# A change to a kernel

A Trainium2 kernel in raw Bass. Each change is traced through the code before it is run; then its result is given, and at the end why.

## The inputs

From the reference program:

~~~python
D_MODEL = 1024
BATCH = 1
SEQ = 1024
DEPTH = 1
HEAD_DIM = 64
N_Q_HEADS = D_MODEL // HEAD_DIM
N_KV_HEADS = max(1, N_Q_HEADS // 8)
GROUP = N_Q_HEADS // N_KV_HEADS
WINDOW = 128
ATTN_BLOCK = 128
ROPE_THETA = 500000.0
ROPE_DIM = HEAD_DIM // 4
Q_WIDTH = N_Q_HEADS * HEAD_DIM
KV_WIDTH = N_KV_HEADS * HEAD_DIM
NEG_INF = -1e30
POOL_WINDOWS = (2, 4, 8, 16)
N_POOL_GROUPS = len(POOL_WINDOWS)
POOL_WIDTH = D_MODEL // 2
POOL_GROUP_WIDTH = POOL_WIDTH // N_POOL_GROUPS
IN_WIDTH = Q_WIDTH + 2 * KV_WIDTH + POOL_WIDTH + 2 * D_MODEL
N_EXPERTS = 32
TOP_K = 4
D_FF = D_MODEL
SWIGLU_ALPHA = 1.702
SWIGLU_LIMIT = 7.0
MOE_BLOCK = 128
RMS_EPS = 1e-5
kernel_name = "hybrid_gated_swa_pool_moe"
_drawn_inputs = setup_inputs
def setup_inputs(seed: int = 0) -> dict:
    key = jax.random.key(seed)
    ks = jax.random.split(key, 20)
    L, D = DEPTH, D_MODEL
    nrm = jax.random.normal
    return {
        "x": nrm(ks[0], (BATCH, SEQ, D), jnp.float32),
        "positions": jnp.broadcast_to(jnp.arange(SEQ, dtype=jnp.int32), (BATCH, SEQ)),
        "norm1_g": 1.0 + 0.05 * nrm(ks[1], (L, D), jnp.float32),
        "w_in": nrm(ks[2], (L, D, IN_WIDTH), jnp.float32) * D ** -0.5,
        "b_in": 0.02 * nrm(ks[3], (L, IN_WIDTH), jnp.float32),
        "attn_sinks": nrm(ks[4], (L, N_Q_HEADS), jnp.float32),
        "w_attn_br": nrm(ks[5], (L, Q_WIDTH, D), jnp.float32) * Q_WIDTH ** -0.5,
        "pool_w": nrm(ks[6], (L, N_POOL_GROUPS, POOL_GROUP_WIDTH, POOL_GROUP_WIDTH), jnp.float32) * POOL_GROUP_WIDTH ** -0.5,
        "pool_scale": 1.0 + 0.1 * nrm(ks[7], (L, POOL_WIDTH), jnp.float32),
        "w_pool_br": nrm(ks[8], (L, POOL_WIDTH, D), jnp.float32) * POOL_WIDTH ** -0.5,
        "w_out": nrm(ks[9], (L, D, D), jnp.float32) * D ** -0.5,
        "norm2_g": 1.0 + 0.05 * nrm(ks[10], (L, D), jnp.float32),
        "w_router": nrm(ks[11], (L, D, N_EXPERTS), jnp.float32) * D ** -0.5,
        "b_router": 0.01 * nrm(ks[12], (L, N_EXPERTS), jnp.float32),
        "w_up": nrm(ks[13], (L, N_EXPERTS, D, 2 * D_FF), jnp.float32) * D ** -0.5,
        "b_up": 0.02 * nrm(ks[14], (L, N_EXPERTS, 2 * D_FF), jnp.float32),
        "w_down": nrm(ks[15], (L, N_EXPERTS, D_FF, D), jnp.float32) * D_FF ** -0.5,
        "b_down": 0.02 * nrm(ks[16], (L, N_EXPERTS, D), jnp.float32),
        "normf_g": 1.0 + 0.05 * nrm(ks[17], (D,), jnp.float32),
    }
def setup_inputs(seed=0):
    import zlib
    import numpy as np
    out = dict(_drawn_inputs(seed))
    spreads = {}
    factors = {'attn_sinks': 4.491, 'b_up': 5.541, 'b_down': 6.387}
    for name, (base, spread) in spreads.items():
        noise = np.random.default_rng([zlib.crc32(name.encode()), seed]).standard_normal(out[name].shape)
        drawn = base * np.exp(spread * noise) if base else spread * noise
        out[name] = __import__('jax').numpy.asarray(drawn.astype(out[name].dtype))
    for name, factor in factors.items():
        out[name] = (out[name] * factor).astype(out[name].dtype)
    return out
~~~

## The kernel

This version passes the check below. Parts that the changes do not touch are left out, as marked.

~~~python
from contextlib import ExitStack
import numpy as np
import concourse.bass as bass
from concourse import mybir
F32 = mybir.dt.float32
F32R = mybir.dt.float32r
I32 = mybir.dt.int32
U32 = mybir.dt.uint32
ALU = mybir.AluOpType
ACT = mybir.ActivationFunctionType
AX_X = mybir.AxisListType.X
P = 128
D = 1024
SEQ = 1024
KT = D // P
HALF = 512
TT = HALF // P
HEADS, KVH, HD = 16, 2, 64
ROPE_DIM, ROPE_THETA = HD // 4, 500000.0
PW = D // 2
POOL_WINDOWS = (2, 4, 8, 16)
NG = len(POOL_WINDOWS)
HIST = 16
O_K = HEADS * HD
O_V = O_K + KVH * HD
O_U = O_V + KVH * HD
O_GA = O_U + PW
O_GP = O_GA + D
E, TOPK, DFF = 32, 4, 1024
# ... lines 30 to 36 stand in the diff
NCODES = SEQ * TOPK
MAX_ITEMS = E + NCODES // ITEM
ITEM_ROW = 64
FREE_CODE = 1 << 20
RAW = 4
SPLIT = 2
SLOT = 2048
PROJ_SLOTS = 8
GATE0 = PROJ_SLOTS
OUT0 = GATE0 + 2 * KT
MIX_SLOTS = OUT0 + 4
SPLITS = PROJ_SLOTS + KT
TILES = ["k0", "k1", "v"] + [f"q{i}" for i in range(8)] + [f"u{i}" for i in range(4)]
ROPED = [0, 1] + list(range(3, 11))
UNITS = TT * HEADS // 2
B_Q, B_U, B_GA, B_GP, B_PS, NB = 2, 10, 14, 22, 30, 34
UP_SLOTS, DOWN_SLOTS = 8, 4
ITEM_SLOTS = UP_SLOTS + DOWN_SLOTS
def rope_freqs():
    half = ROPE_DIM // 2
    f = np.power(np.float32(ROPE_THETA), -np.arange(half, dtype=np.float32) * np.float32(2.0 / ROPE_DIM))
    col = np.zeros((P, 1), np.float32)
    for h in range(P // HD):
        for j in range(ROPE_DIM):
            col[h * HD + j, 0] = f[j % half]
    return col
def shape_constants():
    half = ROPE_DIM // 2
    swap = np.zeros((P, P), np.float32)
    for h in range(P // HD):
        for j in range(half):
            swap[h * HD + j + half, h * HD + j] = -1.0
            swap[h * HD + j, h * HD + j + half] = 1.0
# ... lines 70 to 74 left out
    for g, w in enumerate(POOL_WINDOWS):
# ... lines 76 to 84 left out
def cut_pi():
    two_pi, parts = 2 * np.pi, []
    for _ in range(2):
# ... lines 88 to 92 left out
class Steps:
    def __init__(self, eng, sem, base=0):
        self.eng, self.sem, self.base, self.n = eng, sem, base, 0
    def done(self, ins):
# ... lines 97 to 99 left out
    def wait(self, n=None):
        self.eng.wait_ge(self.sem, self.base + (self.n if n is None else n))
    def link(self, ins):
        self.done(ins)
        self.wait()
# ... lines 105 to 107 left out
def decoder_layer(nc, x, positions, norm1_g, w_in, b_in, attn_sinks, w_attn_br, pool_w, pool_scale,
# ... lines 109 to 113 left out
    w_up, w_down = w_up[0], w_down[0]
# ... lines 115 to 119 left out
    with ExitStack() as whole:
        def sb(name, shape, dt=F32, scope=whole):
            return scope.enter_context(nc.sbuf_tensor(name, shape, dt))
        ps = whole.enter_context(nc.psum_tensor("banks", [P, 8, 512], F32))
        keep = {
            "ps": ps,
            "ident": sb("ident", [P, P]),
# ... lines 127 to 139 left out
def mixer(nc, scope, keep, x_rows, positions, norm1_g, w_in, b_in, attn_sinks, w_attn, pool_w,
          pool_scale, w_pool, w_o, norm2_g, w_router, b_router, c_ident, c_before, c_swap, c_masks,
          c_freq, c_fix, x2_dram, h2_dram, slot_dram, item_dram):
    def sb(name, shape, dt=F32):
        return scope.enter_context(nc.sbuf_tensor(name, shape, dt))
    def sem(name):
        return scope.enter_context(nc.semaphore(name))
    ps, ident = keep["ps"], keep["ident"]
    gates, gate_of = keep["gates"], keep["gate_of"]
    item_row, n_items = keep["item_row"], keep["n_items"]
    before = sb("before", [P, P])
# ... lines 151 to 172 left out
    raw = sb("raw_m", [P, RAW, SLOT])
    w_hi, w_lo = sb("w_hi_m", [P, SPLIT, SLOT], F32R), sb("w_lo_m", [P, SPLIT, SLOT], F32R)
# ... lines 175 to 202 left out
    raw_loaded = [sem(f"raw_loaded{r}") for r in range(RAW)]
# ... lines 204 to 207 left out
    hi_done, lo_done = sem("hi_done"), sem("lo_done")
    xt_ready, h_hi_done, h_lo_done = sem("xt_ready"), sem("h_hi_done"), sem("h_lo_done")
# ... lines 210 to 221 left out
    vstep, pstep = sem("vstep"), sem("pstep")
# ... lines 223 to 257 left out
    def raw_arrived(eng, hf, s):
        eng.wait_ge(raw_loaded[s % RAW], hf * per_half[s % RAW] + arrived[s])
    block = scope.enter_context(nc.Block())
    @block.sync
    def _(sp):
        for hf in range(2):
            sp.wait_ge(x2_stored, hf * 16 * TT)
            sp.wait_ge(h2_rows_done, hf * TT)
            for t in range(TT):
                sp.dma_start(xs[:, t, :], x_rows.rearrange("(h t p) n -> h t p n", p=P, t=TT)[hf, t]).then_inc(x_loaded, 16)
            sp.wait_ge(angles, hf)
            sp.dma_start(pos_i[:], positions.rearrange("a (h n) -> a h n", n=HALF)[:, bass.ds(hf, 1), :].rearrange("a h n -> a (h n)").to_broadcast([P, HALF])).then_inc(pos_loaded, 16)
            for s in range(MIX_SLOTS):
                last = s - RAW
                if last < 0:
                    sp.wait_ge(out_ready, hf * 2 * TT)
                elif last in split_slots:
                    sp.wait_ge(lo_done, hf * SPLITS + split_slots.index(last) + 1)
                else:
                    sp.wait_ge(br_ready, hf * KT + (last - GATE0) // 2 + 1)
                for to, src in loads[s]:
                    sp.dma_start(to, src).then_inc(raw_loaded[s % RAW], 16)
        sp.wait_ge(items_done, 1)
        sp.dma_start(item_dram[0:E, :], first_i[0:E, :]).then_inc(items_stored, 16)
        sp.dma_start(item_dram[E:ITEM_ROW, :], extra_i[0:ITEM_ROW - E, :]).then_inc(items_stored, 16)
        sp.wait_ge(items_stored, 32)
        sp.dma_start(item_row[:], item_dram.rearrange("(a i) c -> a (i c)", a=1)).then_inc(items_loaded, 16)
        sp.wait_ge(items_loaded, 16)
    def hi_part(act, hf, si):
        s = split_slots[si]
        raw_arrived(act, hf, s)
        if si >= SPLIT:
            if si - SPLIT < PROJ_SLOTS:
                act.wait_ge(proj_ready, hf * len(TILES) + slot_last[si - SPLIT] + 1)
            else:
                act.wait_ge(gate_mm, hf * 2 * KT + 2 * (si - SPLIT - PROJ_SLOTS) + 2)
        n = 1024 if s == 1 else SLOT
        nc.scalar.activation(w_hi[:, si % SPLIT, 0:n], raw[:, s % RAW, 0:n], ACT.Copy).then_inc(hi_done, 1)
    def lo_part(dve, hf, si):
        s = split_slots[si]
        dve.wait_ge(hi_done, hf * SPLITS + si + 1)
        n = 1024 if s == 1 else SLOT
        nc.vector.tensor_tensor(w_lo[:, si % SPLIT, 0:n], raw[:, s % RAW, 0:n],
                                w_hi[:, si % SPLIT, 0:n].bitcast(F32), ALU.subtract).then_inc(lo_done, 1)
    @block.scalar
    def _(act):
# ... lines 304 to 313 left out
        for at, c0, n in ((B_Q, 0, 8), (B_U, O_U, NG), (B_GA, O_GA, 8), (B_GP, O_GP, 8)):
# ... lines 315 to 317 left out
        for to, src in consts:
            act.dma_start(to, src).then_inc(const_loaded, 16)
# ... lines 320 to 331 left out
        for hf in range(2):
# ... lines 333 to 338 left out
            for kt in range(KT):
                act.wait_ge(xt_ready, hf * 2 * KT + kt + 1)
                nc.scalar.activation(h_hi[:, kt, :], ps[:, kt % 2, :], ACT.Copy).then_inc(h_hi_done, 1)
            for ti, name in enumerate(TILES):
                act.wait_ge(proj_ready, hf * len(TILES) + ti + 1)
                if name != "v":
                    kind, i = name[0], int(name[1:])
                    to, b = {"k": (k[:, i % 2, P:], i), "q": (q[:, i, :], B_Q + i),
# ... lines 347 to 349 left out
                    nc.scalar.activation(to, ps[:, ti % 2, :], ACT.Identity, bias=bias[:, b:b + 1]).then_inc(proj_evac, 1)
# ... lines 351 to 353 left out
            for n in range(UNITS + 2):
                if n < UNITS:
# ... lines 356 to 363 left out
                    nc.scalar.activation(sexp[:, b, :], sdiff[:, b, :], ACT.Exp, scale=HD ** -0.5).then_inc(exp_done, 1)
                if n >= 2:
# ... lines 366 to 368 left out
                    nc.scalar.activation(probs_t[:, n % 2, :], ps[:, (6, 2)[n % 2], :], ACT.Copy).then_inc(pt_evac, 1)
# ... lines 370 to 381 left out
            for kt in range(KT):
                act.wait_ge(xt_ready, hf * 2 * KT + KT + kt + 1)
                nc.scalar.activation(q[:, kt, :], ps[:, kt % 2, :], ACT.Copy).then_inc(h2t_evac, 1)
# ... lines 385 to 388 left out
    def _(pe):
        pe.wait_ge(const_loaded, 16 * N_CONSTS)
        nc.tensor.transpose(ps[:, 0, 0:NB], bias_rows[:], ident[0:NB, 0:NB]).then_inc(bias_t, 1)
        pe.wait_ge(bias_done, 1)
        pe.wait_ge(ready_const, 1)
        def transposes(hf, second):
            for kt in range(KT):
                if second:
                    if kt == 0:
                        pe.wait_ge(h2_rows_done, hf * TT + TT)
                    if kt >= 2:
                        pe.wait_ge(h2t_evac, hf * KT + kt - 1)
                else:
                    if kt == 0:
                        pe.wait_ge(rows_done, hf * TT + TT)
                    if kt >= 2:
                        pe.wait_ge(h_lo_done, hf * KT + kt - 1)
                for t in range(TT):
                    ins = nc.tensor.transpose(ps[:, kt % 2, P * t:P * t + P], rows[:, t, P * kt:P * kt + P], ident[:])
                ins.then_inc(xt_ready, 1)
# ... lines 409 to 415 left out
        for hf in range(2):
            transposes(hf, 0)
            pe.wait_ge(h_lo_done, hf * KT + KT)
            def rope(ri):
                ti = ROPED[ri]
                src = k[:, ti, P:] if ti < 2 else q[:, ti - 3, :]
# ... lines 422 to 424 left out
                nc.tensor.matmul(ps[:, 2 + ri % 2, :], swap[:], src, start=True, stop=True).then_inc(rope_ready, 1)
            roped = 0
            for ti, name in enumerate(TILES):
                s = tile_slot[ti]
                pe.wait_ge(lo_done, hf * SPLITS + s + 1)
# ... lines 430 to 434 left out
                if name == "v":
                    whi = w_hi[:, r, 0:1024].rearrange("p (k n) -> p k n", n=P)
                    wlo = w_lo[:, r, 0:1024].rearrange("p (k n) -> p k n", n=P)
                    for t in range(TT):
                        at = slice(P * t, P * t + P)
                        ins = three_pass(ps[:, ti % 2, at],
                                         [(h_hi[:, kt, at], h_lo[:, kt, at], whi[:, kt, :], wlo[:, kt, :]) for kt in range(KT)])
                else:
                    c = P * (ti - min(t for t, at in tile_slot.items() if at == s))
                    whi, wlo = slot_view(w_hi, r, 256), slot_view(w_lo, r, 256)
# ... lines 445 to 453 left out
            for n in range(UNITS + 3):
                if n < UNITS:
# ... lines 456 to 458 left out
                    for hh in range(2):
                        at = slice(64 * hh, 64 * hh + 64)
# ... lines 461 to 492 left out
            for m in range(KT):
                si = PROJ_SLOTS + m
                bank = 4 * (m % 2)
                pe.wait_ge(lo_done, hf * SPLITS + si + 1)
                if m >= 2:
                    pe.wait_ge(merged_done, hf * KT + m - 1)
                whi, wlo = slot_view(w_hi, si % SPLIT, 256), slot_view(w_lo, si % SPLIT, 256)
                for j in range(2):
                    c = P * j
                    three_pass(ps[:, bank + j, :], [(whi[:, kt, c:c + P], wlo[:, kt, c:c + P], h_hi[:, kt, :], h_lo[:, kt, :])
                                                    for kt in range(KT)]).then_inc(gate_mm, 1)
# ... lines 504 to 534 left out
    def _(pool):
# ... lines 536 to 553 left out
        for hf in range(2):
            st = Steps(pool, pstep, hf * MIX_POOL_STEPS)
            pool.wait_ge(scattered, hf * 16 * TT * TOPK)
            nc.gpsimd.tensor_copy(half_codes[:], codes[:, bass.ds(hf * TT, TT), :]).then_inc(codes_done, 1)
# ... lines 558 to 560 left out
            for g, w in enumerate(POOL_WINDOWS):
                src, n = u[:, g, :], 1
                i = 0
                while n < w:
                    lo = 2 * n - 1
                    st.link(nc.gpsimd.tensor_tensor(win[i % 2][:, lo:], src[:, lo:], src[:, lo - n:HIST + HALF - n], ALU.add))
                    src, n, i = win[i % 2], 2 * n, i + 1
# ... lines 568 to 597 left out
        pool.iota(x_base, pattern=[[ITEM, ROUNDS - 1], [SLOTS_PER_EXPERT, E]], base=ITEM, channel_multiplier=0, allow_small_or_imprecise_dtypes=True).then_inc(ready_const, 1)
# ... lines 599 to 602 left out
    def _(dve):
        dve.wait_ge(bias_t, 1)
        nc.vector.tensor_copy(bias[:], ps[:, 0, 0:NB])
        nc.vector.tensor_scalar(sinks8[:], sinks[:], float(HD) ** 0.5, None, ALU.mult).then_inc(bias_done, 1)
# ... lines 607 to 611 left out
        for hf in range(2):
            st = Steps(dve, vstep, hf * MIX_VECTOR_STEPS)
            def normalise(second, g_row, done):
                dve.wait_ge(sumsq_done, hf * 2 * TT + TT * second + TT)
                nc.vector.tensor_scalar(rms[:], sumsq[:], 1.0 / D, EPS, ALU.mult, ALU.add).then_inc(ms_done, 1)
                dve.wait_ge(rms_done, hf * 2 + second + 1)
                st.link(nc.vector.reciprocal(rstd[:], rms[:]))
                for t in range(TT):
                    nc.vector.scalar_tensor_tensor(rows[:, t, :], xs[:, t, :], rstd[:, t:t + 1], g_row[:], ALU.mult, ALU.mult).then_inc(done, 1)
# ... lines 621 to 635 left out
            for kt in range(KT):
                dve.wait_ge(h_hi_done, hf * KT + kt + 1)
                nc.vector.tensor_tensor(h_lo[:, kt, :], ps[:, kt % 2, :], h_hi[:, kt, :].bitcast(F32), ALU.subtract).then_inc(h_lo_done, 1)
            dve.wait_ge(cs_ready, hf + 1)
            for ti, name in enumerate(TILES):
                if name == "v":
                    dve.wait_ge(proj_ready, hf * len(TILES) + ti + 1)
                    nc.vector.tensor_tensor(v[:, 1:, :], ps[:, ti % 2, :].rearrange("p (t n) -> p t n", n=P),
                                            bv_row[:].unsqueeze(1).to_broadcast([P, TT, P]), ALU.add).then_inc(v_evac, 1)
                elif ti in ROPED:
# ... lines 646 to 650 left out
                    nc.vector.tensor_tensor(qt, qt, gate[:, 0, :], ALU.add).then_inc(rope_done, 1)
# ... lines 652 to 655 left out
            for n in range(UNITS + 3):
                if n < UNITS:
# ... lines 658 to 662 left out
                    for hh in range(2):
                        at = slice(256 * hh, 256 * hh + 256)
# ... lines 665 to 670 left out
                    nc.vector.tensor_tensor(sdiff[:, b, :], snk, smax[:, b, :], ALU.subtract).then_inc(max_done, 1)
# ... lines 672 to 687 left out
            for g in range(NG):
                dve.wait_ge(mix_ready, hf * NG + g + 1)
                nc.vector.tensor_scalar(pooled[:, g, :], ps[:, (0, 1, 4, 5)[g], :], bias[:, B_PS + g:B_PS + g + 1], None, ALU.mult).then_inc(mix_evac, 1)
            for m in range(KT):
                bank, g2 = 4 * (m % 2), 2 * (m % 2)
                dve.wait_ge(gate_done, hf * 2 * KT + 2 * m + 2)
                dve.wait_ge(br_ready, hf * KT + m + 1)
                nc.vector.tensor_tensor(gate[:, g2, :], ps[:, bank + 2, :], gate[:, g2, :], ALU.mult)
                st.link(nc.vector.tensor_tensor(gate[:, g2 + 1, :], ps[:, bank + 3, :], gate[:, g2 + 1, :], ALU.mult))
                nc.vector.tensor_tensor(merged[:, m, :], gate[:, g2, :], gate[:, g2 + 1, :], ALU.add).then_inc(merged_done, 1)
                if PROJ_SLOTS + m + 2 < SPLITS:
                    lo_part(dve, hf, PROJ_SLOTS + m + 2)
            for n in range(2):
                for t in range(TT):
                    dve.wait_ge(out_ready, hf * 2 * TT + n * TT + t + 1)
                    part = xs[:, t, 512 * n:512 * n + 512]
                    nc.vector.tensor_tensor(part, ps[:, n * TT + t, :], part, ALU.add).then_inc(x2_done, 1)
# ... lines 705 to 707 left out
            st.link(nc.vector.tensor_tensor(logits[:], ps[:, 2, 0:TT * E].rearrange("p (t e) -> p t e", e=E),
                                            br_row[:].unsqueeze(1).to_broadcast([P, TT, E]), ALU.add))
            dve.wait_ge(scattered, hf * 16 * TT * TOPK)
            for t in range(TT):
                tile_at = bass.ds(hf * TT + t, 1)
# ... lines 713 to 715 left out
                nc.vector.tensor_scalar(neg_top[:], top[:, 0:1], -1.0, None, ALU.mult).then_inc(top_done, 1)
# ... lines 717 to 724 left out
                st.link(nc.vector.tensor_scalar(g_t, etop[:], resum[:, 0:1], None, ALU.mult))
                st.link(nc.vector.tensor_tensor(picked[:], onehot[:], g_t.unsqueeze(2).to_broadcast([P, TOPK, E]), ALU.mult))
                st.link(nc.vector.reduce_sum(of_t, picked[:].rearrange("p k e -> p e k"), AX_X))
                dve.wait_ge(rank_ready, hf * TT + t + 1)
                st.link(nc.vector.tensor_tensor(slot_of[:], ps[:, 3, 0:E], base[:], ALU.add))
                nc.vector.tensor_tensor(base[:], ps[:, 3, E:2 * E], base[:], ALU.add)
                st.link(nc.vector.tensor_tensor(picked[:], onehot[:], slot_of[:].unsqueeze(1).to_broadcast([P, TOPK, E]), ALU.mult))
                st.link(nc.vector.reduce_sum(dest_f[:], picked[:], AX_X))
                nc.vector.tensor_copy(dest[:, t, :], dest_f[:]).then_inc(dest_done, 1)
                dve.wait_ge(dest_done, hf * TT + t + 1)
            assert st.n == MIX_VECTOR_STEPS, st.n
        st = Steps(dve, vstep, 2 * MIX_VECTOR_STEPS)
        dve.wait_ge(ready_const, 2)
        st.link(nc.vector.scalar_tensor_tensor(count[:], e_row[:], float(-SLOTS_PER_EXPERT), base[:], ALU.mult, ALU.add))
        for r in range(1, ROUNDS):
            ins = nc.vector.tensor_scalar(over[:, E * (r - 1):E * r], count[:], float(ITEM * r), None, ALU.is_gt)
        st.link(ins)
        st.link(nc.vector.tensor_tensor_scan(order, one_x, over, 0.0, ALU.mult, ALU.add))
        st.link(nc.vector.tensor_scalar(items_f[:], order[:, NX - 1:NX], float(E), None, ALU.add))
        nc.vector.tensor_copy(n_items[:], items_f[:])
        st.link(nc.vector.tensor_scalar(x_pick, order, part1[:, 0:1], None, ALU.is_equal))
        st.link(nc.vector.tensor_tensor(x_pick, x_pick, over, ALU.mult))
        nc.vector.tensor_tensor(x_expert, x_expert, x_pick, ALU.mult)
        st.link(nc.vector.tensor_tensor(x_base, x_base, x_pick, ALU.mult))
# ... lines 749 to 785 stand in the diff
    def n_of(eng):
# ... lines 787 to 961 stand in the diff
        n = n_of(pool)
        def held(eng):
            eng.sem_inc(ticked, 1)
        def fetch_item(item):
            b0 = pool.value_load(item_row[0:1, bass.ds(2 * item + 1, 1)], min_val=0, max_val=E * SLOTS_PER_EXPERT - ITEM)
# ... lines 967 to 973 stand in the diff
                                        bass.IndirectOffsetOnAxis(ap=fetched[:, b, 1:2].bitcast(U32), axis=0)).then_inc(gathered, 16)
        fetch_item(pool.snap(0))
        with pool.Fori(0, n) as item:
            pool.wait_ge(gathered, item * 32 + 32)
            held(pool)
# ... lines 979 to 986 stand in the diff
                                        y[:, b, :], None, bounds_check=NCODES - 1, oob_is_err=False).then_inc(y_scattered, 16)
            pool.wait_ge(y_scattered, item * 32 + 32)
            pool.sem_inc(y_free, 1)
def combine(nc, scope, keep, x2_dram, y_dram, b_down, normf_g, out_rows):
    def sb(name, shape, dt=F32):
        return scope.enter_context(nc.sbuf_tensor(name, shape, dt))
    def sem(name):
        return scope.enter_context(nc.semaphore(name))
    ps, ident, gates, gate_of = keep["ps"], keep["ident"], keep["gates"], keep["gate_of"]
    TILES_C = SEQ // P
    ys = sb("ys", [P, 2, TOPK, D])
    acc = sb("acc", [P, 2, D])
    junk = sb("junk", [P, D])
    bd, gf_row = sb("bd", [E, D]), sb("gf_row", [P, D])
    g_t = sb("g_t", [E, TILES_C, P])
    sumsq, ms, rms, rstd = sb("sumsq_c", [P, 2]), sb("ms_c", [P, 2]), sb("rms_c", [P, 2]), sb("rstd_c", [P, 2])
    loaded = [sem("loaded0"), sem("loaded1")]
    c_loaded, stored = sem("c_loaded"), [sem("stored0"), sem("stored1")]
    gt_ready, gt_done, bias_ready, added, squared, ms_done, rms_done, normed = (
        sem("gt_ready"), sem("gt_done"), sem("bias_ready"), sem("added"), sem("squared"), sem("ms_done_c"), sem("rms_done_c"), sem("normed"))
    vstep = sem("vstep_c")
    VSTEPS = TOPK + 2
# ... lines 1009 to 1013 left out
    def _(sp):
        sp.dma_start(bd[:], b_down).then_inc(c_loaded, 16)
        sp.dma_start(gf_row[:], normf_g.rearrange("(a n) -> a n", a=1).to_broadcast([P, D])).then_inc(c_loaded, 16)
        with sp.Fori(0, TILES_C // 2) as i:
            for b in range(2):
                sp.wait_ge(stored[b], i * 16 + 16)
                for c in range(TOPK):
                    sp.dma_start(ys[:, b, c, :], y4[bass.ds(2 * i + b, 1), :, c, :].rearrange("a p n -> p (a n)")).then_inc(loaded[b], 16)
                sp.dma_start(acc[:, b, :], x8[bass.ds(2 * i + b, 1)].rearrange("a p n -> p (a n)")).then_inc(loaded[b], 16)
    @block.tensor
    def _(pe):
        for t in range(TILES_C):
            ins = nc.tensor.transpose(ps[0:E, t // 4, P * (t % 4):P * (t % 4) + P], gate_of[:, t, :], ident[:])
        ins.then_inc(gt_ready, 1)
        pe.wait_ge(gt_done, 1)
        pe.wait_ge(c_loaded, 32)
        for t in range(TILES_C):
            if t >= 2:
                pe.wait_ge(added, t - 1)
            for c in range(2):
                ins = nc.tensor.matmul(ps[:, 4 + 2 * (t % 2) + c, :], g_t[:, t, :], bd[:, 512 * c:512 * c + 512], start=True, stop=True)
            ins.then_inc(bias_ready, 1)
    @block.vector
    def _(dve):
        dve.wait_ge(gt_ready, 1)
        nc.vector.tensor_copy(g_t[:].rearrange("p t n -> p (t n)"), ps[0:E, 0:2, :].rearrange("p b n -> p (b n)")).then_inc(gt_done, 1)
        dve.wait_ge(c_loaded, 32)
        with dve.Fori(0, TILES_C // 2) as i:
            st = Steps(dve, vstep, i * 2 * VSTEPS)
            for b in range(2):
                g = gates[:, bass.ds(2 * i + b, 1), :].rearrange("p a k -> p (a k)")
                dve.wait_ge(loaded[b], i * 16 * (TOPK + 1) + 16 * (TOPK + 1))
                for c in range(TOPK):
                    st.link(nc.vector.scalar_tensor_tensor(acc[:, b, :], ys[:, b, c, :], g[:, c:c + 1], acc[:, b, :], ALU.mult, ALU.add))
                dve.wait_ge(bias_ready, 2 * i + b + 1)
                nc.vector.tensor_tensor(acc[:, b, :], ps[:, 4 + 2 * b:6 + 2 * b, :].rearrange("p a n -> p (a n)"), acc[:, b, :], ALU.add).then_inc(added, 1)
                dve.wait_ge(squared, 2 * i + b + 1)
                nc.vector.tensor_scalar(ms[:, b:b + 1], sumsq[:, b:b + 1], 1.0 / D, EPS, ALU.mult, ALU.add).then_inc(ms_done, 1)
                dve.wait_ge(rms_done, 2 * i + b + 1)
                st.link(nc.vector.reciprocal(rstd[:, b:b + 1], rms[:, b:b + 1]))
                st.link(nc.vector.scalar_tensor_tensor(acc[:, b, :], acc[:, b, :], rstd[:, b:b + 1], gf_row[:], ALU.mult, ALU.mult))
                dve.sem_inc(normed, 1)
            assert st.n == 2 * VSTEPS, st.n
    @block.scalar
    def _(act):
        for b in range(2):
            act.sem_inc(stored[b], 16)
        with act.Fori(0, TILES_C // 2) as i:
            for b in range(2):
                act.wait_ge(added, 2 * i + b + 1)
                nc.scalar.activation(junk[:], acc[:, b, :], ACT.Square, accum_out=sumsq[:, b:b + 1]).then_inc(squared, 1)
                act.wait_ge(ms_done, 2 * i + b + 1)
                nc.scalar.activation(rms[:, b:b + 1], ms[:, b:b + 1], ACT.Sqrt).then_inc(rms_done, 1)
                act.wait_ge(normed, 2 * i + b + 1)
                act.dma_start(out8[bass.ds(2 * i + b, 1)].rearrange("a p n -> p (a n)"), acc[:, b, :]).then_inc(stored[b], 16)
        for b in range(2):
            act.wait_ge(stored[b], 16 * (TILES_C // 2) + 16)
# ... lines 1071 to 1082 left out
~~~

## The check

Each version is built for the chip and then run in the instruction-level simulator with its race detector on. The run must end, and the outputs must be finite and agree with the reference within bounds. A version can fail by a data race, a semaphore race, a deadlock, NaN or inf, wrong values, a read of memory that it has not written, or a refusal by the build. The simulator fills memory that was never written with NaN and refuses most reads of bytes that still belong to an earlier tile.

## Change 1, to the kernel above

~~~diff
--- before.py
+++ after.py
@@ -30,7 +30,7 @@
 EPS = 1e-5
 ALPHA, LIMIT = 1.702, 7.0
 NEG = -1e30
-ITEM = 160
+ITEM = 152
 SUB = ITEM // 2
 ROUNDS = -(-SEQ // ITEM)
 SLOTS_PER_EXPERT = ROUNDS * ITEM
@@ -749,37 +749,31 @@
         nc.vector.reduce_sum(extra_f[:, 0:1], x_expert, AX_X)
         st.link(nc.vector.reduce_sum(extra_f[:, 1:2], x_base, AX_X))
         nc.vector.tensor_copy(extra_i[:], extra_f[:]).then_inc(items_done, 1)
-RAW_E, SPLIT_E, LEAD = 4, 4, 3
 def experts(nc, scope, keep, w_up, b_up, w_down, h2_dram, y_dram, slot_dram):
     def sb(name, shape, dt=F32):
         return scope.enter_context(nc.sbuf_tensor(name, shape, dt))
     def sem(name):
         return scope.enter_context(nc.semaphore(name))
     ps, ident, item_row, n_items = keep["ps"], keep["ident"], keep["item_row"], keep["n_items"]
-    raw = sb("raw_e", [P, RAW_E, SLOT])
-    w_hi, w_lo = sb("w_hi_e", [P, SPLIT_E, SLOT], F32R), sb("w_lo_e", [P, SPLIT_E, SLOT], F32R)
+    raw = sb("raw_e", [P, ITEM_SLOTS, SLOT])
     fetched = sb("fetched", [SUB, 2, 2], I32)
     in_work = sb("in_work", [SUB, 2, 2], I32)
     tokens = sb("tokens", [SUB, 2, D])
-    xt_hi, xt_lo = sb("xt_hi", [P, KT, ITEM], F32R), sb("xt_lo", [P, KT, ITEM], F32R)
-    a_hi, a_lo = sb("a_hi", [P, KT, ITEM], F32R), sb("a_lo", [P, KT, ITEM], F32R)
-    glu, lin, sig = sb("glu", [P, 2, ITEM]), sb("lin", [P, 2, ITEM]), sb("sig", [P, 2, ITEM])
-    act_out = sb("act_out", [P, 2, 2, ITEM])
+    xt = sb("xt", [P, KT, ITEM])
+    act = sb("act", [P, KT, ITEM])
+    glu, lin, sig = sb("glu", [P, 2, 2, ITEM]), sb("lin", [P, 2, 2, ITEM]), sb("sig", [P, 2, 2, ITEM])
+    yt = sb("yt", [P, KT, ITEM])
     y = sb("y", [SUB, 2, D])
     bup_rows, bup_t = sb("bup_rows", [E, 2 * DFF]), sb("bup_t", [P, 2 * KT, E])
-    bup = sb("bup", [P, 2, 2 * KT])
-    raw_loaded = [sem(f"raw_loaded_e{r}") for r in range(RAW_E)]
+    bup = sb("bup", [P, 2 * KT])
+    raw_loaded = [sem(f"raw_loaded_e{r}") for r in range(ITEM_SLOTS)]
     bup_loaded, bup_tr, bup_ready = sem("bup_loaded"), sem("bup_tr"), sem("bup_ready")
     fetch, copied, gathered, y_scattered = sem("fetch"), sem("copied"), sem("gathered"), sem("y_scattered")
-    hi_done, lo_done, slot_used = sem("hi_done_e"), sem("lo_done_e"), sem("slot_used")
-    xt_ready, xt_hi_done, xt_lo_done = sem("xt_ready_e"), sem("xt_hi_done"), sem("xt_lo_done")
-    up_read, glu_done, sig_done, act_done, a_hi_done, a_lo_done = (
-        sem("up_read"), sem("glu_done"), sem("sig_done"), sem("act_done"), sem("a_hi_done"), sem("a_lo_done"))
-    bias_picked = sem("bias_picked")
-    y_evac_s, y_evac_v = sem("y_evac_s"), sem("y_evac_v")
-    vstep = sem("vstep_e")
-    ticked, y_free = sem("ticked"), sem("y_free")
-    XT = [(0, 0, 3), (1, 3, 3), (2, 6, 2)]
+    slot_used, rows_used, xt_ready, xt_done = sem("slot_used"), sem("rows_used"), sem("xt_ready"), sem("xt_done")
+    up_read, glu_done, sig_done, act_done = sem("up_read"), sem("glu_done"), sem("sig_done"), sem("act_done")
+    yt_done, y_ready, y_done = sem("yt_done"), sem("y_ready"), sem("y_done")
+    bias_picked, ticked, y_free, vstep = sem("bias_picked"), sem("ticked"), sem("y_free"), sem("vstep_e")
+    XT = [(0, 0, 3), (1, 3, 3), (1, 6, 2)]
     QUARTERS = 4
     VSTEPS = QUARTERS
     block = scope.enter_context(nc.Block())
@@ -787,175 +781,140 @@
         return eng.value_load(n_items[0:1, 0:1], min_val=E, max_val=MAX_ITEMS)
     @block.sync
     def _(sp):
+        n = n_of(sp)
         sp.dma_start(bup_rows[:], b_up).then_inc(bup_loaded, 16)
-        def load(s, e, item):
-            r = s % RAW_E
-            if s < UP_SLOTS:
-                quarter, which = divmod(s, 2)
-                src = w_up[e].rearrange("a (k p) n -> p (a k) n", p=P)[:, :, DFF * which + 256 * quarter:DFF * which + 256 * quarter + 256]
-                to = raw[:, r, :].rearrange("p (k n) -> p k n", n=256)
-            else:
-                d = s - UP_SLOTS
-                src = w_down[e].rearrange("a (k p) n -> p (a k) n", p=P)[:, 2 * d:2 * d + 2, :]
-                to = raw[:, r, :].rearrange("p (k n) -> p k n", n=D)
-            sp.dma_start(to, src).then_inc(raw_loaded[r], 16)
-        n = n_of(sp)
         with sp.Fori(0, n) as item:
             e = sp.value_load(item_row[0:1, bass.ds(2 * item, 1)], min_val=0, max_val=E - 1)
             for s in range(ITEM_SLOTS):
-                sp.wait_ge(lo_done, item * ITEM_SLOTS + s + 1)
-                load(s, bass.ds(e, 1), item)
-        for s in range(LEAD):
-            sp.wait_ge(lo_done, n * ITEM_SLOTS + s + 1)
-            load(s, bass.ds(0, 1), 0)
-    def hi_part(act, item, s, ahead):
-        it = item + ahead if ahead else item
-        act.wait_ge(raw_loaded[s % RAW_E], it * (16 * ITEM_SLOTS // RAW_E) + 16 * (s // RAW_E) + 16)
-        act.wait_ge(slot_used, it * ITEM_SLOTS + s + 1)
-        nc.scalar.activation(w_hi[:, s % SPLIT_E, :], raw[:, s % RAW_E, :], ACT.Copy).then_inc(hi_done, 1)
-    def lo_part(dve, item, s, ahead):
-        it = item + ahead if ahead else item
-        dve.wait_ge(hi_done, it * ITEM_SLOTS + s + 1)
-        nc.vector.tensor_tensor(w_lo[:, s % SPLIT_E, :], raw[:, s % RAW_E, :], w_hi[:, s % SPLIT_E, :].bitcast(F32),
-                                ALU.subtract).then_inc(lo_done, 1)
-    def xt_flat(t, k0, nk):
-        return t[:, k0:k0 + nk, :].rearrange("p k n -> p (k n)")
-    def xt_hi_part(act, item):
-        for i, (bank, k0, nk) in enumerate(XT):
-            act.wait_ge(xt_ready, item * 3 + i + 4)
-            nc.scalar.activation(xt_flat(xt_hi, k0, nk), ps[:, bank, 0:nk * ITEM], ACT.Copy).then_inc(xt_hi_done, 1)
-    def xt_lo_part(dve, item):
-        for i, (bank, k0, nk) in enumerate(XT):
-            dve.wait_ge(xt_hi_done, item * 3 + i + 1)
-            nc.vector.tensor_tensor(xt_flat(xt_lo, k0, nk), ps[:, bank, 0:nk * ITEM], xt_flat(xt_hi, k0, nk).bitcast(F32),
-                                    ALU.subtract).then_inc(xt_lo_done, 1)
+                if s < UP_SLOTS:
+                    quarter, which = divmod(s, 2)
+                    w, c0 = w_up, DFF * which + 256 * quarter
+                else:
+                    w, c0 = w_down, 256 * (s - UP_SLOTS)
+                sp.wait_ge(slot_used, item * ITEM_SLOTS + s + 1)
+                sp.dma_start(raw[:, s, :].rearrange("p (k n) -> p k n", n=256),
+                             w[bass.ds(e, 1)].rearrange("a (k p) n -> p (a k) n", p=P)[:, :, c0:c0 + 256]).then_inc(raw_loaded[s], 16)
     @block.scalar
-    def _(act):
-        act.sem_inc(y_evac_s, 2)
-        n = n_of(act)
-        for s in range(LEAD):
-            hi_part(act, 0, s, 0)
-        xt_hi_part(act, 0)
-        with act.Fori(0, n) as item:
-            for s in range(ITEM_SLOTS):
-                hi_part(act, item, (s + LEAD) % ITEM_SLOTS, (s + LEAD) // ITEM_SLOTS)
-                if s < UP_SLOTS and s % 2:
-                    j = s // 2
-                    act.wait_ge(glu_done, item * QUARTERS + j + 1)
-                    nc.scalar.activation(sig[:], glu[:], ACT.Sigmoid, scale=ALPHA).then_inc(sig_done, 1)
-                    act.wait_ge(act_done, item * QUARTERS + j + 1)
-                    nc.scalar.activation(a_hi[:, 2 * j:2 * j + 2, :], act_out[:, j % 2], ACT.Copy).then_inc(a_hi_done, 1)
-                if s == UP_SLOTS:
-                    xt_hi_part(act, item + 1)
-            act.wait_ge(slot_used, item * ITEM_SLOTS + ITEM_SLOTS + SPLIT_E)
-            act.wait_ge(y_free, item + 1)
-            for c in range(2):
-                nc.scalar.activation(y[:, 0, 512 * c:512 * c + 512], ps[0:SUB, 4 + c, :], ACT.Copy).then_inc(y_evac_s, 1)
+    def _(se):
+        def xt_part(item, i):
+            bank, k0, nk = XT[i]
+            se.wait_ge(xt_ready, item * len(XT) + i + 1)
+            nc.scalar.activation(xt[:, k0:k0 + nk, :].rearrange("p k n -> p (k n)"), ps[:, bank, 0:nk * ITEM], ACT.Copy).then_inc(xt_done, 1)
+        n = n_of(se)
+        for i in range(len(XT)):
+            xt_part(0, i)
+        with se.Fori(0, n) as item:
+            for j in range(QUARTERS):
+                se.wait_ge(glu_done, item * QUARTERS + j + 1)
+                nc.scalar.activation(sig[:, j % 2], glu[:, j % 2], ACT.Sigmoid, scale=ALPHA).then_inc(sig_done, 1)
+            xt_part(item + 1, 0)
+            xt_part(item + 1, 1)
+            for d in range(DOWN_SLOTS):
+                se.wait_ge(slot_used, (item + 1) * ITEM_SLOTS + UP_SLOTS + d + 1)
+                nc.scalar.activation(yt[:, 2 * d:2 * d + 2, :].rearrange("p k n -> p (k n)"), ps[:, 3 - d % 2, 0:2 * ITEM], ACT.Copy).then_inc(yt_done, 1)
+            xt_part(item + 1, 2)
     @block.vector
     def _(dve):
-        dve.sem_inc(lo_done, RAW_E)
-        dve.sem_inc(y_evac_v, 2)
+        dve.sem_inc(y_done, 2)
         n = n_of(dve)
         dve.wait_ge(bup_tr, 1)
-        nc.vector.tensor_copy(bup_t[:, 0:KT, :], ps[:, 0, 0:KT * E].rearrange("p (m e) -> p m e", e=E)).then_inc(bup_ready, 1)
+        nc.vector.tensor_copy(bup_t[:, 0:KT, :], ps[:, 0, 0:KT * E].rearrange("p (m e) -> p m e", e=E))
         nc.vector.tensor_scalar(bup_t[:, KT:, :], ps[:, 0, KT * E:2 * KT * E].rearrange("p (m e) -> p m e", e=E), 1.0, None,
                                 ALU.add).then_inc(bup_ready, 1)
-        dve.wait_ge(bup_ready, 2)
-        for s in range(LEAD):
-            lo_part(dve, 0, s, 0)
-        xt_lo_part(dve, 0)
+        dve.wait_ge(bup_ready, 1)
         with dve.Fori(0, n) as item:
             st = Steps(dve, vstep, item * VSTEPS)
             e = dve.value_load(item_row[0:1, bass.ds(2 * item, 1)], min_val=0, max_val=E - 1)
-            nc.vector.tensor_copy(bup[:, 0, :], bup_t[:, :, bass.ds(e, 1)].rearrange("p m a -> p (m a)")).then_inc(bias_picked, 1)
+            nc.vector.tensor_copy(bup[:], bup_t[:, :, bass.ds(e, 1)].rearrange("p m a -> p (m a)")).then_inc(bias_picked, 1)
             dve.wait_ge(bias_picked, item + 1)
-            for s in range(ITEM_SLOTS):
-                lo_part(dve, item, (s + LEAD) % ITEM_SLOTS, (s + LEAD) // ITEM_SLOTS)
-                if s < UP_SLOTS and s % 2:
-                    j = s // 2
-                    bank = 2 * (j % 2)
-                    dve.wait_ge(slot_used, item * ITEM_SLOTS + s + 1 + SPLIT_E)
+            for j in range(QUARTERS):
+                bank, b = 2 * (j % 2), j % 2
+                for which, to, clamp, done in ((0, glu, LIMIT, glu_done), (1, lin, LIMIT + 1, up_read)):
+                    dve.wait_ge(slot_used, (item + 1) * ITEM_SLOTS + 2 * j + which + 1)
                     for c in range(2):
-                        ins = nc.vector.tensor_scalar(glu[:, c, :], ps[:, bank, ITEM * c:ITEM * c + ITEM],
-                                                      bup[:, 0, 2 * j + c:2 * j + c + 1], LIMIT, ALU.add, ALU.min)
-                    ins.then_inc(glu_done, 1)
-                    for c in range(2):
-                        ins = nc.vector.tensor_scalar(lin[:, c, :], ps[:, bank + 1, ITEM * c:ITEM * c + ITEM],
-                                                      bup[:, 0, KT + 2 * j + c:KT + 2 * j + c + 1], LIMIT + 1, ALU.add, ALU.min)
-                    ins.then_inc(up_read, 1)
-                    dve.wait_ge(sig_done, item * QUARTERS + j + 1)
-                    st.link(nc.vector.tensor_tensor(sig[:], glu[:], sig[:], ALU.mult))
-                    nc.vector.scalar_tensor_tensor(act_out[:, j % 2].rearrange("p c n -> p (c n)"), lin[:].rearrange("p c n -> p (c n)"),
-                                                   1.0 - LIMIT, sig[:].rearrange("p c n -> p (c n)"), ALU.max, ALU.mult).then_inc(act_done, 1)
-                    dve.wait_ge(a_hi_done, item * QUARTERS + j + 1)
-                    nc.vector.tensor_tensor(a_lo[:, 2 * j:2 * j + 2, :], act_out[:, j % 2], a_hi[:, 2 * j:2 * j + 2, :].bitcast(F32),
-                                            ALU.subtract).then_inc(a_lo_done, 1)
-                if s == UP_SLOTS:
-                    xt_lo_part(dve, item + 1)
-            dve.wait_ge(slot_used, item * ITEM_SLOTS + ITEM_SLOTS + SPLIT_E)
+                        col = KT * which + 2 * j + c
+                        ins = nc.vector.tensor_scalar(to[:, b, c, :], ps[:, bank + which, ITEM * c:ITEM * c + ITEM],
+                                                      bup[:, col:col + 1], clamp, ALU.add, ALU.min)
+                    ins.then_inc(done, 1)
+                dve.wait_ge(sig_done, item * QUARTERS + j + 1)
+                st.link(nc.vector.tensor_tensor(sig[:, b], glu[:, b], sig[:, b], ALU.mult))
+                dve.wait_ge(up_read, item * QUARTERS + j + 1)
+                nc.vector.scalar_tensor_tensor(act[:, 2 * j:2 * j + 2, :].rearrange("p c n -> p (c n)"), lin[:, b].rearrange("p c n -> p (c n)"),
+                                               1.0 - LIMIT, sig[:, b].rearrange("p c n -> p (c n)"), ALU.max, ALU.mult).then_inc(act_done, 1)
             dve.wait_ge(y_free, item + 1)
-            for c in range(2):
-                nc.vector.tensor_copy(y[:, 1, 512 * c:512 * c + 512], ps[0:SUB, 6 + c, :]).then_inc(y_evac_v, 1)
-            assert st.n == VSTEPS, st.n
+            for half in range(2):
+                dve.wait_ge(y_ready, item * 2 + half + 1)
+                for b in range(2):
+                    ins = nc.vector.tensor_copy(y[:, b, 512 * half:512 * half + 512], ps[0:SUB, 4 + 2 * b + half, :])
+                ins.then_inc(y_done, 1)
     @block.tensor
     def _(pe):
-        pe.sem_inc(slot_used, SPLIT_E)
-        pe.sem_inc(xt_ready, 3)
+        pe.sem_inc(slot_used, ITEM_SLOTS)
+        pe.sem_inc(rows_used, 1)
         pe.wait_ge(bup_loaded, 16)
         for m in range(2 * KT):
             ins = nc.tensor.transpose(ps[:, 0, E * m:E * m + E], bup_rows[:, P * m:P * m + P], ident[0:E, 0:E])
         ins.then_inc(bup_tr, 1)
-        pe.wait_ge(bup_ready, 2)
+        pe.wait_ge(bup_ready, 1)
         n = n_of(pe)
-        def transposes(item):
-            pe.wait_ge(gathered, item * 32 + 32)
-            for i, (bank, k0, nk) in enumerate(XT):
-                for kt in range(k0, k0 + nk):
-                    for b in range(2):
-                        c = ITEM * (kt - k0) + SUB * b
-                        ins = nc.tensor.transpose(ps[:, bank, c:c + SUB], tokens[:, b, P * kt:P * kt + P], ident[0:SUB, 0:SUB])
-                ins.then_inc(xt_ready, 1)
-        transposes(0)
+        def transposes(item, i):
+            bank, k0, nk = XT[i]
+            if i == 0:
+                pe.wait_ge(gathered, item * 32 + 32)
+            if i == 2:
+                pe.wait_ge(xt_done, item * len(XT) + 2)
+            for kt in range(k0, k0 + nk):
+                for b in range(2):
+                    c = ITEM * (kt - k0) + SUB * b
+                    ins = nc.tensor.transpose(ps[:, bank, c:c + SUB], tokens[:, b, P * kt:P * kt + P], ident[0:SUB, 0:SUB])
+            ins.then_inc(xt_ready, 1)
+        def y_transposes(item, d):
+            pe.wait_ge(yt_done, item * DOWN_SLOTS + d + 1)
+            for m in (2 * d, 2 * d + 1):
+                for b in range(2):
+                    ins = nc.tensor.transpose(ps[0:SUB, 4 + 2 * b + m // 4, P * (m % 4):P * (m % 4) + P],
+                                              yt[:, m, SUB * b:SUB * b + SUB], ident[:])
+            if d % 2:
+                ins.then_inc(y_ready, 1)
+        for i in range(len(XT)):
+            transposes(0, i)
         with pe.Fori(0, n) as item:
-            pe.wait_ge(xt_lo_done, item * 3 + 3)
-            for s in range(UP_SLOTS):
-                quarter, which = divmod(s, 2)
-                r = s % SPLIT_E
-                pe.wait_ge(lo_done, item * ITEM_SLOTS + s + 1 + RAW_E)
-                if quarter >= 2 and not which:
-                    pe.wait_ge(up_read, item * QUARTERS + quarter - 1)
-                bank = 2 * (quarter % 2) + which
-                whi = w_hi[:, r, :].rearrange("p (k n) -> p k n", n=256)
-                wlo = w_lo[:, r, :].rearrange("p (k n) -> p k n", n=256)
+            for s in range(ITEM_SLOTS):
+                up = s < UP_SLOTS
+                d = s - UP_SLOTS
+                pe.wait_ge(raw_loaded[s], item * 16 + 16)
+                if s == 0:
+                    pe.wait_ge(xt_done, item * len(XT) + len(XT))
+                if up:
+                    quarter, which = divmod(s, 2)
+                    bank = 2 * (quarter % 2) + which
+                    if quarter >= 2 and not which:
+                        pe.wait_ge(up_read, item * QUARTERS + quarter - 1)
+                else:
+                    bank = 3 - d % 2
+                    if d == 0:
+                        pe.wait_ge(up_read, item * QUARTERS + QUARTERS)
+                        transposes(item + 1, 0)
+                        transposes(item + 1, 1)
+                        pe.wait_ge(act_done, item * QUARTERS + QUARTERS - 1)
+                    if d >= 2:
+                        pe.wait_ge(yt_done, item * DOWN_SLOTS + d - 1)
+                w = raw[:, s, :].rearrange("p (k n) -> p k n", n=256)
+                x = xt if up else act
                 for c in range(2):
-                    to = ps[:, bank, ITEM * c:ITEM * c + ITEM]
-                    at = slice(P * c, P * c + P)
                     for kt in range(KT):
-                        nc.tensor.matmul(to, whi[:, kt, at], xt_hi[:, kt, :], start=kt == 0, stop=False)
-                        nc.tensor.matmul(to, whi[:, kt, at], xt_lo[:, kt, :], start=False, stop=False)
-                        ins = nc.tensor.matmul(to, wlo[:, kt, at], xt_hi[:, kt, :], start=False, stop=kt == KT - 1)
+                        if s == UP_SLOTS and c == 0 and kt == KT - 2:
+                            pe.wait_ge(act_done, item * QUARTERS + QUARTERS)
+                        ins = nc.tensor.matmul(ps[:, bank, ITEM * c:ITEM * c + ITEM], w[:, kt, P * c:P * c + P], x[:, kt, :],
+                                               start=kt == 0, stop=kt == KT - 1)
                 ins.then_inc(slot_used, 1)
-            pe.wait_ge(up_read, item * QUARTERS + QUARTERS)
-            transposes(item + 1)
-            for d in range(DOWN_SLOTS):
-                s = UP_SLOTS + d
-                r = s % SPLIT_E
-                pe.wait_ge(lo_done, item * ITEM_SLOTS + s + 1 + RAW_E)
-                pe.wait_ge(a_lo_done, item * QUARTERS + d + 1)
-                if d == 0:
-                    pe.wait_ge(y_evac_s, item * 2 + 2)
-                    pe.wait_ge(y_evac_v, item * 2 + 2)
-                whi = w_hi[:, r, :].rearrange("p (k n) -> p k n", n=D)
-                wlo = w_lo[:, r, :].rearrange("p (k n) -> p k n", n=D)
-                for f in range(2):
-                    ft = 2 * d + f
-                    for b in range(2):
-                        at = slice(SUB * b, SUB * b + SUB)
-                        for a, w in ((a_hi, whi), (a_hi, wlo), (a_lo, whi)):
-                            for c in range(2):
-                                ins = nc.tensor.matmul(ps[0:SUB, 4 + 2 * b + c, :], a[:, ft, at], w[:, f, 512 * c:512 * c + 512],
-                                                       start=ft == 0 and a is a_hi and w is whi, stop=ft == KT - 1 and a is a_lo)
-                ins.then_inc(slot_used, 1)
+                if d == 1:
+                    pe.wait_ge(y_done, item * 2 + 2)
+                if d >= 1:
+                    y_transposes(item, d - 1)
+            transposes(item + 1, 2)
+            pe.sem_inc(rows_used, 1)
+            y_transposes(item, DOWN_SLOTS - 1)
     @block.gpsimd
     def _(pool):
         pool.sem_inc(y_free, 1)
@@ -967,7 +926,7 @@
             for b in range(2):
                 pool.dma_start(fetched[:, b, :], slot_dram[bass.ds(b0 + SUB * b, SUB), :]).then_inc(fetch, 16)
             pool.wait_ge(fetch, item * 32 + 32)
-            pool.wait_ge(xt_ready, item * 3 + 3)
+            pool.wait_ge(rows_used, item + 1)
             held(pool)
             for b in range(2):
                 pool.indirect_dma_start(tokens[:, b, :], None, h2_dram,
@@ -979,8 +938,7 @@
             nc.gpsimd.tensor_copy(in_work[:], fetched[:]).then_inc(copied, 1)
             pool.wait_ge(copied, item + 1)
             fetch_item(item + 1)
-            pool.wait_ge(y_evac_s, item * 2 + 4)
-            pool.wait_ge(y_evac_v, item * 2 + 4)
+            pool.wait_ge(y_done, item * 2 + 4)
             held(pool)
             for b in range(2):
                 pool.indirect_dma_start(y_dram, bass.IndirectOffsetOnAxis(ap=in_work[:, b, 0:1].bitcast(U32), axis=0),
~~~

### Trace

1. The diff, hunk by hunk.
 - Constants: `ITEM` goes from 160 to 152, so `SUB` is 76.
 - Experts buffers: the hi/lo split goes. `raw` has twelve slots of its own; new are `xt`, `act`, double-buffered `glu/lin/sig`, `yt`, and a one-copy `bup`.
 - Semaphores: `hi_done`, `lo_done`, `y_evac_*` and others go. `rows_used`, `xt_done`, `yt_done`, `y_ready`, `y_done` come in. `XT` now puts its third part in bank 1.
 - Sync: loads wait on `slot_used`, with no prefetch tail.
 - Scalar: sigmoid, `xt_part`, and `yt` evacuation from banks 3 and 2.
 - Vector: glu/lin/act, then `y` copies out of banks 4 to 7.
 - Tensor: plain fp32 matmuls, split transposes, `y_transposes`.
 - Gpsimd: the gather waits on `rows_used`, and the scatter waits on `y_done`.

2. Sizes. `ROUNDS = -(-1024 // 152)` = 7, as with 160. `MAX_ITEMS` = 32 + 26 = 58. `fetch_item(item + 1)` at the last trip reads index 2·58+1 = 117, inside the 128 entries of `item_row`. In a bank, 3·152·4 = 1824 bytes fits 2048. In SBUF, `raw` is 12·8 KiB = 96 KiB, equal to the old raw plus hi plus lo. The smaller buffers sum to 21888 bytes against 26880. Space shrinks.

3. Weight slots. `pe.sem_inc(slot_used, ITEM_SLOTS)` gives 12. Sync at item 0 waits for 1 to 12, so all loads go out. At item 1, s = 0 it waits for 13, met by the matmul increment of slot 0 in item 0. The PE waits `raw_loaded[s]` ≥ item·16+16, one DMA per slot per item. Each slot has its own semaphore, so no two DMAs in flight share one. This closes.

4. Up quarters. Banks are 2·(quarter%2)+which. Quarter 2 waits `up_read` ≥ item·4+1, set by the lin read of quarter 0. The vector engine waits for (item+1)·12+2j+which+1, which for j = 0, which = 0 at item 0 is 13, reached after slot 0. `sig_done` and `up_read` are waited on before the readers. Does the sigmoid overwrite `sig[:, b]` while quarter j−2 reads it? Scalar waits `glu_done` item·4+j+1, an increment the vector engine issues after the wait in the `st.link` of quarter j−1; that queue is strict FIFO. Closed.

5. `bup_ready` now gets one increment, from the second of two vector instructions. Both the PE and the vector engine wait for 1, and the first copy precedes on the same FIFO queue. The kernel's `bias` copy relies on `bias_done` in the same shape. The operands are legal: one PSUM input each.

6. Down slots. Bank 3 for d = 0 and 2, bank 2 for d = 1 and 3. d = 2 waits `yt_done` ≥ item·4+1, the evacuation of d = 0. The act reads: `act_done` ≥ item·4+3 covers kt 0 to 5, and the wait at kt = 6 covers the last quarter. `start` for c = 1 clears bank bits only after c = 0 is complete, so no open group is hurt.

7. y path. `y_transposes(item, 0)` and `(item, 1)` write banks 4 and 6; the next two write 5 and 7. `y_done` starts at 2; d = 1 waits item·2+2, met at item 0. `y_ready` rises at d = 1 and d = 3, matching the vector waits item·2+half+1. The scatter waits item·2+4. Consistent.

8. Token rows, traced with numbers. Question: does `rows_used` replace the old `xt_ready` wait correctly? The old code waited `xt_ready` ≥ item·3+3 with 3 given at the start; the prologue's `transposes(0)` raised it to 6, so the fetch of item 1 (needing 6) was released by the prologue.

 Now `pe.sem_inc(rows_used, 1)` gives 1 at the start. `fetch_item(pool.snap(0))` waits `pool.wait_ge(rows_used, item + 1)` for 1: met. The gather of item 0 brings `gathered` to 32. The PE prologue `for i in range(len(XT)): transposes(0, i)` runs, waiting `gathered` ≥ 32 and `xt_done` ≥ 2, supplied by scalar's prologue `xt_part(0, i)`. It raises `xt_ready` to 3. It contains no `rows_used` increment, so that stays at 1.

9. Pool trip 0: `gathered` ≥ 32 passes, the copy to `in_work` runs, then `fetch_item(item + 1)` is called with 1. It waits `rows_used` ≥ 2 before gathering item 1.

 PE trip 0: slots 0 to 7 run. At s = 8, d = 0, it passes `up_read` ≥ 4 and then runs `transposes(item + 1, 0)`, which begins with `pe.wait_ge(gathered, item * 32 + 32)` for argument 1, so `gathered` ≥ 64. Those 32 come only from the gather of item 1, issued after the pool's wait for 2.

 The second `rows_used` increment is the `pe.sem_inc(rows_used, 1)` after `transposes(item + 1, 2)`, at the end of trip 0, beyond the PE's stuck wait. Could something else raise it? Every new line of the tensor block is printed and shows only those two increments; no other engine raises the semaphore. The cycle is closed: pool waits for the PE, the PE waits for the pool.

10. Does the stuck point depend on data? `n_items` has a minimum of `E` = 32, so trip 0 always runs and always meets both waits.

11. The same increment has another weakness. `pe.sem_inc(rows_used, 1)` follows transposes that read `tokens`, with no wait between. The Trainium skill's PSUM page says a sequencer-only increment waits only for dispatch of prior engine instructions, not their completion. By itself it does not show that the rows have been read. This lies after the stuck wait in trip 0, so it is never reached.

12. Remaining: the prologue fits. `transposes(0, 2)` overwrites bank 1 only after `xt_done` 2, and `transposes(0, 0)` overwrites bank 0 after `bup_ready`. Nothing earlier than step 9 fails on the printed lines.

13. Weighing: the certain fault is the cycle between `rows_used` ≥ 2 in the pool and `gathered` ≥ 64 on the PE in the first item, on every schedule. The weak increment of step 11 comes later. The forecast is a run that stops in trip 0 of the expert loop with the engines waiting for ever.

Verdict before the run: it deadlocks (chance of passing: 3 in 100).

### Result

The version deadlocked.

~~~text
DeadlockException: Deadlock detected!
simulate(): machine quiescent with 32 timeline(s) still parked — deadlock:
  core 0 I-6879: parked on SemWait { wait: SyncWait { sync_type: semaphore, id: 184, ant_name: Some("xt_ready"), wait_mode: sem_ge_reg, wait_value: None, wait_reg: Some("Activation_tmp_6876") }, receive_overhead_ns: 8 }
  core 0 I-7028: parked on SemWait { wait: SyncWait { sync_type: semaphore, id: 191, ant_name: Some("y_ready"), wait_mode: sem_ge_reg, wait_value: None, wait_reg: Some("DVE_tmp_7025") }, receive_overhead_ns: 7 }
  core 0 I-7255: parked on SemWait { wait: SyncWait { sync_type: semaphore, id: 180, ant_name: Some("gathered"), wait_mode: sem_ge_reg, wait_value: None, wait_reg: Some("PE_tmp_7252") }, receive_overhead_ns: 29 }
[cut]
~~~

## Trying a fix

Step 9 found this cycle: the PE line, parked on `gathered`, is its wait for 64, while the pool needs `rows_used` 2. Waiting for `xt_ready` at `item * 3` releases the gather after the previous item's transposes complete, which also cures step 11's dispatch-only increment.

~~~diff
--- before.py
+++ after.py
@@ -770,5 +770,5 @@
     bup_loaded, bup_tr, bup_ready = sem("bup_loaded"), sem("bup_tr"), sem("bup_ready")
     fetch, copied, gathered, y_scattered = sem("fetch"), sem("copied"), sem("gathered"), sem("y_scattered")
-    slot_used, rows_used, xt_ready, xt_done = sem("slot_used"), sem("rows_used"), sem("xt_ready"), sem("xt_done")
+    slot_used, xt_ready, xt_done = sem("slot_used"), sem("xt_ready"), sem("xt_done")
     up_read, glu_done, sig_done, act_done = sem("up_read"), sem("glu_done"), sem("sig_done"), sem("act_done")
     yt_done, y_ready, y_done = sem("yt_done"), sem("y_ready"), sem("y_done")
@@ -851,5 +851,4 @@
     def _(pe):
         pe.sem_inc(slot_used, ITEM_SLOTS)
-        pe.sem_inc(rows_used, 1)
         pe.wait_ge(bup_loaded, 16)
         for m in range(2 * KT):
@@ -914,5 +913,4 @@
                     y_transposes(item, d - 1)
             transposes(item + 1, 2)
-            pe.sem_inc(rows_used, 1)
             y_transposes(item, DOWN_SLOTS - 1)
     @block.gpsimd
@@ -927,5 +925,5 @@
                 pool.dma_start(fetched[:, b, :], slot_dram[bass.ds(b0 + SUB * b, SUB), :]).then_inc(fetch, 16)
             pool.wait_ge(fetch, item * 32 + 32)
-            pool.wait_ge(rows_used, item + 1)
+            pool.wait_ge(xt_ready, item * 3)
             held(pool)
             for b in range(2):
~~~

The gather of item 0 needs 0, and that of item 1 needs 3, which the prologue's transposes supply; each later gather needs the three parts of the previous item, finished in the preceding PE trip. The increments sit on the transposes, so the rows are free. No space is added. The waits of the later trips have only been counted by hand, so a race or a wrong value first exposed there is the remaining risk, judged small. Chance of passing: 87 in 100.

The patched version passed the check.

The run confirms that trip 0 no longer blocks and that the later trips' waits, races and values pass the check; the patched version was not run on a chip. The patch cures the fault. The gather already needed all three parts of the previous item's transposes, so no overlap is given up, only the separate `rows_used`. No run tested step 11's increment by itself, so what is said of it rests on the code.

## Why change 1 failed

The rule comes from the code: a wait can pass only if its increment does not stand behind another wait that needs the first one's outcome. Before the change the pool waited for `xt_ready` at `item * 3 + 3`; 3 given at the start and 3 raised by the prologue's transposes made the 6 that item 1 needs. A chip would hang as well, since the program itself holds the cycle (not run).

The trace in hindsight. Step 9 decided it, with step 8 showing why the older `xt_ready` wait was released by the prologue while `rows_used` was not; both hold. The counts that decide it also hold: `rows_used` 1 against 2, `gathered` 32 against 64.

The failing run does not settle step 11, the `sem_inc` that may fire before the transposes have finished reading `tokens`, because it stops earlier. The patched version lacks that weakness: it waits on `xt_ready`, which the last transpose of each part itself increments.

To carry over. When a new semaphore replaces one that a prologue also raised, count the prologue's own increments, then check whether the first in-loop increment stands behind a wait that needs it.
